# A change to a kernel

A Trainium2 kernel in raw Bass. Each change is traced through the code before it is run; then its result is given, and at the end why.

## The inputs

From the reference program:

~~~python
D_MODEL = 1024
BATCH = 1
SEQ = 128
DEPTH = 2
DEC_BATCH = 1
DEC_SEQ = 256
PAST_LEN = 128
GRID_W = 64
N_A_LAYERS = (DEPTH + 1) // 2
N_C_LAYERS = DEPTH // 2
MIX_W = D_MODEL
A_W = MIX_W // 2
HD_A = 64
H_A = A_W // HD_A
W_LORA = 64
A_LORA = 64
G_LORA = 128
A_COLS = 3 * A_W + 2 * W_LORA + 2 * A_LORA + G_LORA
B_W = MIX_W - A_W
H_B = 4
GD_B = B_W // H_B
CHUNK = 128
AB_COLS = A_COLS + 2 * B_W
CONV_W = 31
CONV_HALF = CONV_W // 2
N_KEYS = 128
N_EXPERTS = N_KEYS * N_KEYS
PEER_HEADS = 8
PEER_TOPK = 16
D_QUERY = 256
D_HALF = D_QUERY // 2
PEER_BLOCK = 128
EPS = 1e-6
LN_EPS = 1e-5
GN_EPS = 64e-5
kernel_name = 'hybrid_rwkv7_gmlp_conformer_peer_dit_step'
~~~

The reference program's inputs, by name, type and shape:

~~~text
x_prompt: float32 [1, 128, 1024]
x_sample: float32 [1, 256, 1024]
state_rwkv: float32 [1, 1, 2, 8, 64, 64]
c: float32 [1, 1024]
c_ctx: float32 [1024]
w_mod: float32 [2, 1024, 6144]
b_mod: float32 [2, 6144]
norm1: float32 [2, 1024]
norm2: float32 [2, 1024]
norm_f: float32 [1024]
w_in_ab: float32 [1, 1024, 2944]
mu_a: float32 [1, 1920]
w0: float32 [1, 2, 512]
w2: float32 [1, 2, 64, 512]
a0: float32 [1, 2, 512]
a2: float32 [1, 2, 64, 512]
g2: float32 [1, 128, 512]
k_k: float32 [1, 512]
k_a: float32 [1, 512]
r_k: float32 [1, 512]
lnx_g: float32 [1, 512]
lnx_b: float32 [1, 512]
lnv_g: float32 [1, 512]
lnv_b: float32 [1, 512]
w_s: float32 [1, 4, 128, 128]
b_s: float32 [1, 4, 128]
w_out_ab: float32 [1, 1024, 1024]
w_pw1: float32 [1, 1024, 2048]
b_pw1: float32 [1, 2048]
conv_k: float32 [1, 31, 1024]
conv_b: float32 [1, 1024]
lnc_g: float32 [1, 1024]
lnc_b: float32 [1, 1024]
w_pw2: float32 [1, 1024, 1024]
b_pw2: float32 [1, 1024]
w_query: float32 [2, 1024, 2048]
sub_keys: float32 [2, 2, 128, 128]
expert_u: float32 [2, 16384, 1024]
expert_v: float32 [2, 16384, 1024]
~~~

## The kernel

This version passes the check below. Parts that the changes do not touch are left out, as marked.

~~~python
from contextlib import ExitStack
import numpy as np
import concourse.bass as bass
from concourse import mybir
P = 128
D = 1024
DC = D // P
T_CTX, T_LAT = 128, 256
T = T_CTX + T_LAT
GROUPS = ((0, T_CTX), (T_CTX, T))
A_W = 512
HEAD = 64
NP_ = A_W // P
A_CH = 15
IN_CH = 23
CHUNK = 64
NCH = T // CHUNK
TS = T + 1
LAT0 = T_CTX + 1
CONV_W, HALO = 31, 15
# ... lines 21 to 29 stand in the diff
IN_SPLIT = 3
QT = 4
JQ = NK // QT
GRP = T // JQ
# ... lines 34 to 48 left out
SMALL = [
    ("ident", 128), ("mean_d", 128), ("iota", 128), ("zeros", 128), ("b_mod", 96), ("norm1", 16), ("norm2", 16),
    ("norm_f", 8), ("b_pw1", 16), ("conv_k", 8 * CONV_W), ("conv_b", 8), ("lnc_g", 8), ("lnc_b", 8), ("b_pw2", 8),
    ("sk", 2 * 2 * P), ("cvec", 16), ("sel", 4),
]
MIXER = [
    ("mean_p", 128), ("head_sum", 128), ("head_mean", 128), ("strict", 128), ("incl", 128), ("bands", 12 * 64),
    ("eye64", 64), ("keep", 2 * TS), ("pick", 128), ("mu", 15), ("w0", 8), ("a0", 8), ("k_k", 4), ("k_a", 4),
# ... lines 57 to 60 left out
def offsets(entries):
    at, out = 0, {}
    for name, n in entries:
        out[name] = (at, n)
        at += n
# ... lines 66 to 72 stand in the diff
    POS[_part] = _at
# ... lines 74 to 80 stand in the diff
START = [("q", j) for j in range(16)] + [("u", j) for j in range(JQ)]
N_START = len(START)
ROUTED = N_START - 3
PHASES = (
# ... lines 85 to 94 left out
        self.eng, self.sem, self.n = eng, sem, 0
# ... lines 96 to 136 left out
for _k, _d, _s in ((6, 0, 0), (7, 0, 2), (9, 1, 0)):
    for _q in range(4):
        MOD_STEP[RW_AT[(_d, "US"[_q % 2], _s + _q // 2)]] = (_k, _q)
for _k, _d, _s in ((6, 0, 2), (9, 1, 2)):
# ... lines 141 to 147 left out
def build_trunk(nc, x_t, small_d, mixer_d, w_tiles, e_u, e_v, y_t, s_new):
    ctx = ExitStack()
    with ctx:
        def sb(name, cols, dt=F32):
            return ctx.enter_context(nc.sbuf_tensor(name, [P, cols], dt))
        def sem(name):
            return ctx.enter_context(nc.semaphore(name))
        x_sb = sb("x_sb", DC * T)
        x3 = x_sb[:, :].rearrange("p (c t) -> p c t", t=T)
        ring = sb("ring", RING * D)
        small = sb("small", NSMALL)
        modv = sb("modv", 192)
        scale = sb("scale", 2 * 2 * 16)
        epsb = sb("epsb", 4)
        iota_h = sb("iota_h", P, F16)
        IN_AT = 20032
        MROW = D
        ARENA = 44096 - NMIXER - DC * T - 4
        with ExitStack() as mixers:
            h_sb = mixers.enter_context(nc.sbuf_tensor("h_sb", [P, DC * T + 4], F32))
            smallm = mixers.enter_context(nc.sbuf_tensor("smallm", [P, NMIXER], F32))
            arena = mixers.enter_context(nc.sbuf_tensor("arena", [P, ARENA], F32))
        with ExitStack() as parts:
            parts.enter_context(nc.sbuf_tensor("before_parts", [P, DC * T + 4 + NMIXER + IN_AT], F32))
            in_split = parts.enter_context(nc.sbuf_tensor("in_split", [P, IN_SPLIT * 2 * D], F32R))
            in_h = parts.enter_context(nc.sbuf_tensor("in_h", [P, 2 * DC * T], F32R))
        assert IN_AT + IN_SPLIT * 2 * D + 2 * DC * T <= ARENA - MROW
        in_hp = in_h[:, :].rearrange("p (x c t) -> p x c t", x=2, t=T)
        h3 = h_sb[:, 0:DC * T].rearrange("p (c t) -> p c t", t=T)
        split = sb("split", SPLIT * 2 * D, F32R)
# ... lines 178 to 190 left out
        bank = [halves[i // 4][:, i % 4 * 512:i % 4 * 512 + 512] for i in range(8)]
# ... lines 192 to 194 left out
        def sm(name, a=0, b=None):
            buf, at = (small, SM) if name in SM else (smallm, MX)
            o, n = at[name]
            return buf[:, o + a:o + (n if b is None else b)]
        def ar(o, n):
            assert o + n <= ARENA, (o, n)
            return arena[:, o:o + n]
# ... lines 202 to 207 stand in the diff
        tile_used = sem("split_tile_used")
        hi_ready = sem("tile_rounded")
        lo_ready = sem("tile_rest_ready")
        s_mixer = sem("mixer_consts_landed")
        row_ready = sem("mod_rows_evacuated")
# ... lines 213 to 230 left out
        mod_ready = sem("mod_scale_ready")
# ... lines 232 to 257 left out
        st_in = sem("stat_inputs")
        st_mm = sem("stat_products")
# ... lines 260 to 268 left out
        conv_act = sem("conv_activated")
        gm_norm = sem("gmlp_normed")
        out_used = sem("expert_out_added")
        res_done = sem("residual_added")
        ln_ready = sem("conv_inverse_root_ready")
        ln_spread = sem("conv_inverse_root_spread")
# ... lines 275 to 282 stand in the diff
        q_evac = sem("q_evacuated")
        s_mm = sem("scores_product")
        s_evac = sem("scores_evacuated")
        s_free = sem("scores_used")
# ... lines 287 to 298 left out
        sq3 = ar(0, 3072).rearrange("p (c t) -> p c t", t=T)
        root = ar(3072, T)
        rstd = ar(3072 + T, T)
        o = 0
        zs = ar(o, A_CH * TS).rearrange("p (c t) -> p c t", t=TS); o += A_CH * TS
        ZP = o
        zp = ar(o, A_CH * (TS + 2)).rearrange("p (c t) -> p c t", t=TS + 2)
        GM = ZP + A_CH * (TS + 2)
        gu = ar(GM, 4 * T).rearrange("p (c t) -> p c t", t=T)
        gv = ar(GM + 1536, 4 * T).rearrange("p (c t) -> p c t", t=T)
        gc = ar(GM + 3072, 4 * T).rearrange("p (c t) -> p c t", t=T)
        gs = ar(GM + 4608, 4 * T).rearrange("p (c t) -> p c t", t=T)
        gtok = ar(GM + 6144, 12 * P)
        yb = h_sb[:, 1540:1540 + 4 * T].rearrange("p (c t) -> p c t", t=T)
        kdsum = h_sb[:, 0:1540].rearrange("p (c t) -> p c t", t=TS)
        zshift = ar(GM + 7680, 2 * TS).rearrange("p (c t) -> p c t", t=TS)
        o = ZP
        def take(n):
            nonlocal o
            r = ar(o, n)
            o += n
            return r
        def c4(a):
            return a.rearrange("p (c t) -> p c t", t=TS)
# ... lines 323 to 327 left out
        xs_, us_ = ar(lt_o + 1536, 512), ar(lt_o + 1536 + 512, 512)
        tmp1, tmp2, tmp3 = (c4(ar(lt_o + i * 1540, 1540)) for i in range(3))
# ... lines 330 to 339 left out
        ya3 = ar(ZP + 1540, 4 * T)
        zc = ar(0, DC * NROW * ROWP).rearrange("p (c r t) -> p c r t", c=DC, t=ROWP)
        CO = DC * NROW * ROWP
        acc = ar(CO, DC * T).rearrange("p (c t) -> p c t", t=T)
        acq = ar(CO + 3072, DC * T).rearrange("p (c t) -> p c t", t=T)
        accs = ar(CO + 6144, DC * T).rearrange("p (c t) -> p c t", t=T)
        lroot = ar(CO + 9216 + T, T)
# ... lines 347 to 353 stand in the diff
        oh_i = hot_i[:, :].rearrange("p (s t i) -> p s t i", s=2, i=P)
        oh_j = hot_j[:, :].rearrange("p (t j) -> p t j", j=JQ)
        oh_g = hot_g[:, :].rearrange("p (t y j) -> p t y j", t=GRP, y=2)
        routeT = routes_t[:, :].rearrange("p (k t u) -> p k t u", t=T, u=2)
# ... lines 358 to 366 left out
        def take(n):
# ... lines 368 to 370 left out
            assert o <= 2 * QW
# ... lines 372 to 375 left out
        both = take(4096)
# ... lines 377 to 390 left out
        gsum = take(24).rearrange("p (b h k) -> p b h k", b=3, k=1)
        routes = take(3 * T).rearrange("p (k b x) -> p k b x", k=3, b=3)
        mrow = arena[:, ARENA - MROW:ARENA]
# ... lines 394 to 401 stand in the diff
            return bank[4 + g if g < 3 else 3]
        def norm_bufs(which):
            return ((sq3, h3, root, rstd), (psq, ph, proot, prstd), (fsq, ph, proot, prstd))[which]
        def row(a, m):
            return a[:, m, :].rearrange("p (r t) -> p r t", t=ROW)
        block = ctx.enter_context(nc.Block())
        @block.sync
        def _(sp):
            def put(n, src, free, count):
                if free is not None:
                    sp.wait_ge(free, count)
                sl = n % RING
                sp.dma_start(ring[:, sl * D:(sl + 1) * D], src).then_inc(w_land[sl], 16)
            def load(n, src):
                m = n - RING
                if m < 0:
                    put(n, src, None, 0)
                elif m < N_DENSE0:
                    put(n, src, dense_used, dense(m))
                elif m < POS["pw1"]:
                    put(n, src, lo_ready, m - N_DENSE0 + 1)
                elif m < POS["peer1"]:
                    put(n, src, dense_used, dense(m))
                else:
                    put(n, src, lo_ready, SEQ_TILES + m - POS["peer1"] + 1)
            def experts(l, wq):
                base = POS["peer%d" % l]
                E0 = SEQ_TILES * l
                for k, (kind, j) in enumerate(START):
                    load(base + k, w_tiles[wq + j] if kind == "q" else e_u[l, j])
                for first, uq, vq, _ in PHASES:
                    kinds = [(e_u, uq)] * (uq is not None) + [(e_v, vq)] * (vq is not None)
                    steps = 4 // len(kinds)
                    with sp.Fori(0, JQ // steps) as it:
                        for k in range(4):
                            src, q = kinds[k % len(kinds)]
                            j = val(it, steps, q * JQ + k // len(kinds))
                            put(base + first + k, src[l, bass.ds(j, 1), :, :].rearrange("o i d -> (o i) d"),
                                lo_ready, val(it, 4, E0 + first + k - RING + 1))
            sp.dma_start(small[:, :], small_d).then_inc(s_small, 16)
# ... lines 442 to 450 stand in the diff
                    sp.dma_start(smallm[:, half:], mixer_d[:, half:]).then_inc(s_mixer, 16)
            sp.wait_ge(rw_evV, RW_EV[RW_AT[(1, "S", 1)]][1])
            for d in range(2):
                sp.dma_start(s_new[d].rearrange("q p i -> p q i"), sm("s0", d * 256, (d + 1) * 256)
                             .rearrange("p (q i) -> p q i", i=HEAD)).then_inc(s_out, 16)
            experts(0, T_Q0)
            for n in range(POS["pw1"], POS["peer1"]):
                load(n, w_tiles[n - POS["pw1"] + T_PW1])
            experts(1, T_Q1)
            for c in range(0, DC, 2):
                sp.wait_ge(y_ready, c + 2)
                sp.dma_start(y_t.rearrange("(c p) t -> p c t", p=P)[:, c:c + 2], ph[:, c:c + 2]).then_inc(s_out, 16)
            sp.wait_ge(s_out, 16 * (2 + DC // 2))
        @block.gpsimd
        def _(pool):
            pool.memset(zp[:, :, 0:1], 0.0).then_inc(pool_init, 1)
            pool.memset(zp[:, :, T_CTX + 1:T_CTX + 2], 0.0).then_inc(pool_init, 1)
            pool.memset(zp[:, :, TS + 1:TS + 2], 0.0).then_inc(pool_init, 1)
            pool.memset(epsb[:, 0:1], EPS * (32.0 / D) ** 2).then_inc(pool_init, 1)
            pool.memset(epsb[:, 1:2], LN_EPS / 16).then_inc(pool_init, 1)
            pool.memset(epsb[:, 2:3], GN_EPS).then_inc(pool_init, 1)
            pool.memset(epsb[:, 3:4], LN_EPS * (32.0 / D) ** 2).then_inc(pool_init, 1)
            def rests(l):
                n0, e0 = POS["peer%d" % l], SEQ_TILES * l
                def rest(k, i=0):
                    r, p_ = (n0 + k) % RING, (e0 + k) % SPLIT
                    pool.wait_ge(hi_ready, val(i, 4, e0 + k + 1))
                    pool.tensor_tensor(split[:, (2 * p_ + 1) * D:(2 * p_ + 2) * D], ring[:, r * D:(r + 1) * D],
                                       split[:, 2 * p_ * D:(2 * p_ + 1) * D].bitcast(F32), ALU.subtract)\
# ... lines 480 to 487 left out
                with pool.Fori(0, POOL_TILES // 4 - 1) as it:
                    for k in range(4, 8):
                        rest(k, it)
            for m in range(IN_CH):
# ... lines 492 to 496 left out
                r, o = (POS["in"] + m) % RING * D, m % IN_SPLIT * 2 * D
                pool.wait_ge(in_hi, m + 1)
                pool.tensor_tensor(in_split[:, o + D:o + 2 * D], ring[:, r:r + D], in_split[:, o:o + D].bitcast(F32),
                                   ALU.subtract).then_inc(in_lo, 1)
# ... lines 501 to 525 stand in the diff
            def round_tile(l, e, it=None):
                n = POS["peer%d" % l] + e
                r, p_ = n % RING, (SEQ_TILES * l + e) % SPLIT
                i = 0 if it is None else it
                act.wait_ge(w_land[r], val(i, 16, 16 * (n // RING + 1)))
                act.wait_ge(tile_used, val(i, 4, SEQ_TILES * l + e + 1))
                act.activation(split[:, 2 * p_ * D:(2 * p_ + 1) * D], ring[:, r * D:(r + 1) * D], ACT.Copy)\
                   .then_inc(hi_ready, 1)
            def in_round(m):
                n = POS["in"] + m
                act.wait_ge(w_land[n % RING], 16 * (n // RING + 1))
                o = m % IN_SPLIT * 2 * D
                act.activation(in_split[:, o:o + D], ring[:, n % RING * D:(n % RING + 1) * D], ACT.Copy)\
                   .then_inc(in_hi, 1)
            def norm_act(l, which, ready=None, count=None):
                u = norm_n[0]
                norm_n[0] += 1
                sq3, h3, root = norm_bufs(which)[:3]
# ... lines 544 to 547 left out
                act.wait_ge(ss_ready, u + 1)
                act.activation(root[:, 0:TQ], bank[0][:, 0:TQ], ACT.Sqrt, bias=epsb[:, 0:1], scale=(32.0 / D) ** 2)\
                   .then_inc(rt_ready, 1)
                if (l, which) == (0, 0):
# ... lines 552 to 561 stand in the diff
                        for e in range(EARLY):
                            round_tile(l, e)
                    for c in range(DC):
                        act.wait_ge(xn_ready, DC * u + c + 1)
                        a, b = GROUPS[1]
                        act.activation(h3[:, c, a:b], sq3[:, c, a:b], ACT.Identity,
                                       scale=scale5[:, l, which, c, 1:2],
                                       bias=mod4[:, l, 24 * which + c, 1:2]).then_inc(h_ready, 1)
                        if (l, which) == (0, 0):
                            act.wait_ge(h_ready, c + 1)
                            act.activation(in_hp[:, 0, c], h3[:, c], ACT.Copy).then_inc(in_h_hi, 1)
                        if which == 1:
                            act.wait_ge(h_ready, DC * (2 * l + 1) + c + 1)
                            act.activation(hp4[:, 0, c], ph[:, c], ACT.Copy).then_inc(hi_h, 1)
# ... lines 576 to 581 left out
            for m in range(IN_CH):
                act.wait_ge(dense_used, dense(POS["in"] + m))
                if m + IN_SPLIT < IN_CH:
                    in_round(m + IN_SPLIT)
                ps = bank[m % 4]
                if m < A_CH:
                    st.mark(act.activation(zp[:, m, 1:1 + T_CTX], ps[:, 0:T_CTX], ACT.Copy))
                    act.activation(zp[:, m, 1 + LAT0:1 + TS], ps[:, T_CTX:T], ACT.Copy).then_inc(z_evac, 1)
                else:
                    dst = gu[:, m - 15, :] if m < 19 else gv[:, m - 19, :]
                    act.activation(dst, ps[:, 0:T], ACT.Copy).then_inc(z_evac, 1)
# ... lines 593 to 595 left out
            act.wait_ge(st_mm, 8)
            act.activation(gs[:, 0, :], bank[4][:, 0:T], ACT.Sqrt, bias=epsb[:, 1:2], scale=1.0 / 16).then_inc(st_rt, 1)
            for g in range(4):
                act.wait_ge(gm_t, g + 1)
                act.activation(gtok[:, g * T:(g + 1) * T], bank[g][:, 0:T], ACT.Copy).then_inc(gm_te, 1)
            mod_evac(2)
            act.wait_ge(zs_ready, A_CH)
# ... lines 603 to 607 left out
            mod_evac(3)
            act.wait_ge(kk_ss, 4)
            act.activation(tmp1[:, 0, :], bank[4][:, 0:TS], ACT.Sqrt).then_inc(kk_rt, 1)
            for d in range(2):
# ... lines 612 to 625 left out
                act.activation(rt_, tmp3, ACT.Exp, scale=-DECAY).then_inc(ex_ready, 1)
                act.activation(kt_, tmp3, ACT.Exp, scale=DECAY).then_inc(ex_ready, 1)
                act.wait_ge(lw_sum, 2 * d + 2)
                act.activation(at_, tmp1, ACT.Exp, scale=-DECAY).then_inc(ex_ready, 1)
                mod_evac((5, 8)[d])
                for j, (dd, name, g, e) in enumerate(RW_JOBS):
# ... lines 632 to 651 left out
                    if name in ("X", "U"):
                        w = 256 * len(SCAN[d][g])
                        act.activation(dst[:, 0:w], ps[:, 0:w], ACT.Copy).then_inc(rw_evA, 1)
                    else:
                        act.activation(dst, ps[:, :], ACT.Copy).then_inc(rw_evA, 1)
# ... lines 657 to 660 left out
            for p in range(4):
                act.wait_ge(st_mm, 12 + p + 1)
                act.activation(gmean[:, p, :], bank[4 + p][:, 0:TS], ACT.Sqrt, bias=epsb[:, 2:3]).then_inc(st_rt, 1)
            norm_act(0, 1, res_done, lambda c: c + 1)
            def peer_act(l):
# ... lines 666 to 668 left out
                for e, (kind, j) in enumerate(START):
                    act.wait_ge(tile_used, E0 + e + 1 + SPLIT)
                    if kind == "q":
                        if j >= 2:
                            act.wait_ge(s_mm, 16 * l + j - 1)
                        act.activation(q_sb[:, j % 2, :], bank[j % 2][:, 0:T], ACT.Copy).then_inc(q_evac, 1)
# ... lines 675 to 688 left out
                for first, uq, vq, gq_ in PHASES:
# ... lines 690 to 692 left out
                    def coef_hi(i, s):
                        v = val(i, steps, V0 + vq * JQ + s)
                        sl = s % 2
                        act.activation(cp4[:, sl, 0, :],
                                       buf4[:, vq % 2, bass.ds(val(i, steps, s), 1), :].rearrange("p o t -> p (o t)"),
                                       ACT.Copy).then_inc(chi, 1)
                    def body(i, last):
                        for s in range(steps):
                            e = first + w * s
                            if uq is not None:
# ... lines 703 to 705 left out
                                round_tile(l, e + SPLIT, it=i)
                                ub = 6 if vq is not None else (6, 5)[s % 2]
                                act.activation(buf4[:, uq % 2, bass.ds(val(i, steps, s), 1), :]
# ... lines 709 to 711 left out
                            if vq is not None:
                                if not (last and s == steps - 1):
                                    coef_hi(i, s + 1)
                                if not (last and vq == QT - 1):
                                    act.wait_ge(tile_used, val(i, 4, E0 + e + 1 + SPLIT))
                                    round_tile(l, e + SPLIT, it=i)
# ... lines 718 to 723 left out
                    with act.Fori(0, n - 1) as it:
                        body(it, False)
                    body(n - 1, True)
                for b in range(3):
                    for hf in range(2):
                        act.activation(otok[:, b, hf * 512:(hf + 1) * 512], bank[2 * b + hf][:, :], ACT.Copy)\
                           .then_inc(out_evac, 1)
            def scores(l, j):
# ... lines 732 to 734 left out
                act.activation(sc_sb[:, j % 2, :, :], bank[2 + j % 2][:, 0:T].rearrange("p (b k) -> p b k", k=P),
                               ACT.Copy).then_inc(s_evac, 1)
            peer_act(0)
            norm_act(1, 0, out_used, lambda c: 2 * c + 2)
            for m in range(8):
                act.wait_ge(dense_used, dense(POS["pw1"] + 2 * m + 1))
                act.activation(glug[:, m % 2, :], bank[2 * (m % 2) + 1][:, 0:T], ACT.Sigmoid,
                               bias=sm("b_pw1", 8 + m, 9 + m)).then_inc(glu_g, 1)
                act.wait_ge(glu_done, m + 1)
                act.activation(zc[:, m, 0, HALO + ROW:ROWP], zc[:, m, 1, HALO:2 * HALO], ACT.Copy)\
# ... lines 745 to 761 stand in the diff
            act.wait_ge(st_mm, 18)
            act.activation(lroot[:, 0:TQ], bank[5][:, 0:TQ], ACT.Sqrt, bias=epsb[:, 3:4], scale=(32.0 / D) ** 2)\
               .then_inc(st_rt, 1)
            for c in range(DC):
# ... lines 766 to 777 stand in the diff
            norm_act(0, 2, out_used, lambda c: 16 + 2 * c + 2)
        @block.tensor
        def _(pe):
            norm_n = [0]
            def landed(n):
                pe.wait_ge(w_land[n % RING], 16 * (n // RING + 1))
            def wt(n, c):
                o = (n % RING) * D + c * P
                return ring[:, o:o + P]
            def norm_pe(which=0):
                sq3 = norm_bufs(which)[0]
                u = norm_n[0]
                norm_n[0] += 1
                for c in range(DC):
                    pe.wait_ge(sq_ready, DC * u + c + 1)
                    for g in range(4):
                        mm = pe.matmul(bank[0][32 * g:32 * g + 32, 0:TQ], sm("mean_d", 0, 32),
                                       sq3[:, c, TQ * g:TQ * g + TQ], start=(c == 0), stop=(c == DC - 1),
                                       skip_group_check=True)
                mm.then_inc(ss_ready, 1)
            def norm_spread(which=0):
                rstd = norm_bufs(which)[3]
# ... lines 800 to 805 left out
            def linear(n, out, rhs, ready=None, before=0):
                landed(n)
                for c in range(DC):
                    if ready is not None:
                        pe.wait_ge(ready, before + c + 1)
                    mm = pe.matmul(out, wt(n, c), rhs[c], start=(c == 0), stop=(c == DC - 1))
                mm.then_inc(dense_used, 1)
            hs = [h3[:, c, :] for c in range(DC)]
            pe.sem_inc(tok_mm, 2)
            pe.sem_inc(tile_used, SPLIT)
            pe.wait_ge(silc_ready, 1)
            def mod_step(k, q):
# ... lines 818 to 825 stand in the diff
                    landed(POS["mod%d" % k] + c)
                for c in (2 * q, 2 * q + 1):
                    n = POS["mod%d" % k] + c
                    for hf in range(2):
                        o = (n % RING) * D + hf * 512
                        g = 32 * (hf + 2 * (c % 2))
                        mm = pe.matmul(mod_bank(k)[g:g + 2, :], sil3[:, c, :], ring[:, o:o + 512],
                                       start=False, stop=True, skip_group_check=True)
                    mm.then_inc(dense_used, 1)
# ... lines 835 to 840 stand in the diff
                    pe.wait_ge(mod_added, k)
                for c in range(8):
                    o = MOD_COL + 2 * c
                    r, hf = (k % 2) * 512 + c % 4 * P, c // 4
                    mm = pe.matmul(bank[7][:, o:o + 2], mrow[:, r:r + P], sm("sel", 2 * hf, 2 * hf + 2),
# ... lines 846 to 855 stand in the diff
                    pe.wait_ge(z_evac, m - 3)
                pe.wait_ge(in_lo, m + 1)
                for c in range(DC):
                    if m == 0:
                        pe.wait_ge(in_h_lo, c + 1)
                    for x, y in PARTS:
                        o = (m % IN_SPLIT * 2 + x) * D + c * P
                        mm = pe.matmul(bank[m % 4][:, 0:T], in_split[:, o:o + P], in_hp[:, y, c, :],
                                       start=(c == 0 and x == 0 and y == 0), stop=(c == DC - 1 and x == 1))
                mm.then_inc(dense_used, 1)
            pe.wait_ge(z_evac, IN_CH)
            pe.wait_ge(s_mixer, 32)
            for g in range(4):
                pe.matmul(bank[g][:, 0:T], sm("mean_p"), gv[:, g, :], start=True, stop=True).then_inc(st_mm, 1)
            for g in range(4):
                pe.wait_ge(act_ready, g + 1)
                pe.matmul(bank[4][32 * g:32 * g + 32, 0:T], sm("mean_p", 0, 32), gs[:, g, :], start=True, stop=True,
                          skip_group_check=True).then_inc(st_mm, 1)
            pe.wait_ge(st_in, 4)
            mod_step(2, 0)
# ... lines 876 to 879 left out
            for g in range(4):
                pe.wait_ge(gm_norm, g + 1)
                for b in range(3):
                    mm = pe.transpose(bank[g][:, b * P:(b + 1) * P], gc[:, g, b * P:(b + 1) * P], sm("ident"))
                mm.then_inc(gm_t, 1)
                if g < 3:
                    mod_step(2, g + 1)
            for g in range(4):
                pe.wait_ge(gm_te, g + 1)
                pe.matmul(half_bank(g)[:, 0:T].rearrange("p (b t) -> p b t", t=P), sm("keep", 1, 2)[0:1].to_broadcast([1, P]),
                          sm("b_s", g * P, (g + 1) * P)[0:1].unsqueeze(1).to_broadcast([1, 3, P]), start=True,
                          stop=False, skip_group_check=True)
                for b in range(3):
                    mm = pe.matmul(half_bank(g)[:, b * P:(b + 1) * P], gtok[:, g * T + b * P:g * T + (b + 1) * P],
                                   sm("w_sT", g * P, (g + 1) * P), start=False, stop=True, skip_group_check=True)
                mm.then_inc(gm_mm, 1)
                if g == 1:
                    mod_turn(2)
                if g == 2:
                    mod_step(3, 0)
            for q in range(1, 4):
                mod_step(3, q)
            pe.wait_ge(act_ready, 7)
            pe.wait_ge(gm_ev, 4)
            for p in range(4):
                pe.matmul(bank[4][32 * p:32 * p + 32, 0:TS], sm("head_sum", 48, 80), tmp2[:, p, :], start=True,
                          stop=True, skip_group_check=True).then_inc(kk_ss, 1)
            mod_turn(3)
# ... lines 908 to 913 left out
            for d in range(2):
# ... lines 915 to 943 left out
                for j, (dd, name, g, e) in enumerate(RW_JOBS):
# ... lines 945 to 959 left out
                    if name in ("X", "U", "S", "Y"):
                        s = g
                        for ci, (chain, c) in enumerate(SCAN[d][s]):
                            which = 0 if chain == "lat" else 1
# ... lines 964 to 1040 left out
            for p in range(4):
                pe.matmul(bank[p][:, 0:TS], sm("head_mean"), ysum[:, p, :], start=True, stop=True).then_inc(st_mm, 1)
            pe.wait_ge(act_ready, 8)
            for p in range(4):
                pe.matmul(bank[4 + p][:, 0:TS], sm("head_mean"), gq[:, p, :], start=True, stop=True)\
                  .then_inc(st_mm, 1)
            pe.wait_ge(sc_ready, 3)
            for p in range(4):
                pe.matmul(bank[p][:, 0:TS], sm("head_sum"), tmp0[:, p, :], start=True, stop=True).then_inc(kk_ss, 1)
# ... lines 1050 to 1059 left out
            for m in range(RING):
# ... lines 1061 to 1065 left out
                mm.then_inc(dense_used, 1)
# ... lines 1067 to 1072 left out
            def peer_pe(l):
# ... lines 1074 to 1116 left out
                for first, uq, vq, gq_ in PHASES:
# ... lines 1118 to 1147 left out
                    def values(e, sl):
                        for b in range(3):
                            for hf in range(2):
                                for x, y in PARTS:
                                    mm = pe.matmul(bank[2 * b + hf][:, :], cp4[:, sl, x, b * P:(b + 1) * P],
                                                   part(e, y, hf * 512, (hf + 1) * 512), start=False, stop=True,
                                                   skip_group_check=True)
                        mm.then_inc(tile_used, 1)
                    def body(i):
                        for s in range(steps):
# ... lines 1158 to 1172 left out
                            elif gq_ is not None:
# ... lines 1174 to 1176 left out
                    with pe.Fori(0, JQ // steps) as it:
                        body(it)
                pe.wait_ge(out_evac, 6 * l + 6)
                for c in range(DC):
                    if c >= 2:
                        pe.wait_ge(out_used, 16 * l + 2 * c - 2)
                    for b in range(3):
                        mm = pe.transpose(bank[6 + c % 2][:, b * P:(b + 1) * P], otok[:, b, c * P:(c + 1) * P],
                                          sm("ident"))
                    mm.then_inc(out_t, 1)
            peer_pe(0)
            norm_pe()
            norm_spread()
# ... lines 1190 to 1195 stand in the diff
                    if m >= 2:
# ... lines 1197 to 1209 stand in the diff
                    mm = pe.matmul(bank[5][32 * g:32 * g + 32, 0:TQ], sm("mean_d", 0, 32),
                                   acq[:, c, TQ * g:TQ * g + TQ], start=(c == 0), stop=(c == DC - 1),
                                   skip_group_check=True)
            mm.then_inc(st_mm, 1)
            pe.wait_ge(ln_ready, 1)
            for g in range(4):
# ... lines 1216 to 1229 stand in the diff
            peer_pe(1)
            norm_pe(2)
            norm_spread(2)
        @block.vector
        def _(dve):
# ... lines 1235 to 1239 left out
            def bc(ap, shape):
                return ap.to_broadcast(shape)
            def norm_inverse(which):
                root, rstd = norm_bufs(which)[2:]
# ... lines 1244 to 1246 left out
            def norm_dve(l, which):
                sq3, h3 = norm_bufs(which)[:2]
                final = which == 2
                if (l, which) != (0, 0):
                    norm_inverse(which)
# ... lines 1252 to 1257 left out
                dve.wait_ge(mod_ready, 2 * l + which + 1)
                a, b = GROUPS[0]
                first = st.n
                for c in range(DC + 1):
                    if c < DC:
                        st.mark(dve.tensor_tensor(quarters(sq3[:, c, :]), quarters(x3[:, c, :]), spread, ALU.mult))
                    if c >= 1:
                        dve.wait_ge(v_step, first + c)
                        dve.tensor_scalar(h3[:, c - 1, a:b], sq3[:, c - 1, a:b], scale5[:, l, which, c - 1, 0:1],
                                          mod4[:, l, 24 * which + c - 1, 0:1], ALU.mult, ALU.add)\
                           .then_inc(xn_ready, 1)
            def mod_add(k):
                dve.wait_ge(row_mm, k + 1)
                o = MOD_COL
                dve.tensor_tensor(modv[:, 16 * k:16 * k + 16].rearrange("p (c g) -> p c g", g=2),
                                  bank[7][:, o:o + 16].rearrange("p (c g) -> p c g", g=2),
                                  sm("b_mod", 8 * k, 8 * k + 8).unsqueeze(2).to_broadcast([P, 8, 2]), ALU.add)\
                   .then_inc(mod_added, 1)
                dve.wait_ge(mod_added, k + 1)
                l, n = k // 6, k % 6 // 3
                if k % 3 == 1:
                    dve.scalar_tensor_tensor(
                        scale5[:, l, n], mod4[:, l, 24 * n + 8:24 * n + 16], 1.0,
                        sm("norm%d" % (n + 1), 8 * l, 8 * l + 8).unsqueeze(2).to_broadcast([P, 8, 2]),
                        ALU.add, ALU.mult).then_inc(mod_ready, 1)
# ... lines 1283 to 1296 left out
            for g in range(4):
                dve.wait_ge(st_mm, g + 1)
# ... lines 1299 to 1301 left out
            for g in range(4):
                dve.wait_ge(gm_spread, g + 1)
                st.link(dve.tensor_tensor(gc[:, g, :], gc[:, g, :], spread_bank(g)[:, 0:T], ALU.mult))
                dve.tensor_scalar(gc[:, g, :], gc[:, g, :], sm("lnv_g", g, g + 1), sm("lnv_b", g, g + 1),
                                  ALU.mult, ALU.add).then_inc(gm_norm, 1)
# ... lines 1307 to 1311 left out
            dve.wait_ge(zs_ready, A_CH)
# ... lines 1313 to 1324 left out
            for d in range(2):
# ... lines 1326 to 1366 left out
                for j, (dd, name, g, e) in enumerate(RW_JOBS):
# ... lines 1368 to 1386 left out
                    elif name == "D0":
                        dve.wait_ge(lt_ready, 18 * d + g + 1)
                        st.mark(dve.tensor_tensor(grp(dm), ps3, eye, ALU.add))
                        dve.tensor_tensor(grp(dT), grp(em), eye, ALU.add).then_inc(rw_evV, 1)
                        dve.wait_ge(rw_evV, RW_EV[j][1])
                        dve.tensor_tensor(grp(em), grp(ltm), band(1), ALU.mult).then_inc(lt_ready, 1)
                    elif name[:2] == "GT":
                        lev = LEVELS.index(int(name[2:]))
                        dve.tensor_tensor(grp(dT), grp(dT), ps3, ALU.add).then_inc(rw_evV, 1)
                        if lev + 1 < len(LEVELS):
                            dve.tensor_tensor(grp(em), grp(ltm), band(lev + 2), ALU.mult).then_inc(lt_ready, 1)
                    elif name == "S":
                        s = g
                        n = len(SCAN[d][s])
                        for ci, (chain, c) in enumerate(SCAN[d][s]):
                            which = 0 if chain == "lat" else 1
# ... lines 1403 to 1436 left out
            for p in range(4):
                dve.wait_ge(st_mm, 8 + p + 1)
# ... lines 1439 to 1441 left out
            for p in range(4):
                dve.wait_ge(kk_ss, 4 + p + 1)
                dve.tensor_tensor(rt_[:, p, :], zs[:, 8 + p, :], bank[p][:, 0:TS], ALU.mult).then_inc(bonus_read, 1)
# ... lines 1445 to 1465 left out
            for m in range(8):
                dve.wait_ge(dense_used, dense(POS["out"] + m))
# ... lines 1468 to 1489 left out
            def peer_dve(l):
# ... lines 1491 to 1544 left out
                for first, uq, vq, gq_ in PHASES:
# ... lines 1546 to 1582 left out
                    def gate_half(i, s, h):
# ... lines 1584 to 1590 left out
                        dst = buf4[:, gq_ % 2, :, bass.ds(val(i, steps * GRP, s * GRP + h * GRP // 2), GRP // 2)]
                        dve.tensor_reduce(total, cols, AX, ALU.add).then_inc(sum_ready, 1)
# ... lines 1593 to 1595 left out
                    def body(i, last):
                        for s in range(steps):
# ... lines 1598 to 1611 left out
                            if gq_ is not None:
                                gb = 7 if (vq is not None) else (7, 4)[s % 2]
                                dve.wait_ge(tok_mm, val(i, steps, M0 + gq_ * JQ + s + 3))
                                dst = buf4[:, gq_ % 2, :, bass.ds(val(i, steps * GRP, s * GRP), GRP)]
# ... lines 1616 to 1630 left out
                    with dve.Fori(0, n - 1) as it:
                        body(it, False)
# ... lines 1633 to 1640 left out
            def conv(m, i, t):
                out = row((acc, accs)[t % 2], m)
                dve.wait_ge(conv_tap, val(i, TAP_ROUND, m * DVE_TAPS + t - 1))
                dve.scalar_tensor_tensor(out, zc[:, m, :, bass.ds(val(i, TAP_ROUND, t), ROW)],
# ... lines 1645 to 1654 stand in the diff
                    zc[:, m, :, HALO:HALO + ROW], bank[2 * (m % 2)][:, 0:T].rearrange("p (r t) -> p r t", t=ROW),
                    sm("b_pw1", m, m + 1), glug[:, m % 2, :].rearrange("p (r t) -> p r t", t=ROW),
                    ALU.add, ALU.mult).then_inc(glu_done, 1)
                if m >= 2:
                    conv_join(m - 2)
                dve.wait_ge(halo_done, 2 * m + 2)
                dve.tensor_scalar(row(acc, m), zc[:, m, :, 0:ROW], sm("conv_k", m, m + 1), sm("conv_b", m, m + 1),
                                  ALU.mult, ALU.add).then_inc(conv_tap, 1)
# ... lines 1663 to 1683 stand in the diff
                residual(1, 16, m, pw2t[:, m % 2, :], None).then_inc(res_done, 1)
            dve.wait_ge(res_done, 16)
            norm_dve(1, 1)
            peer_dve(1)
            dve.wait_ge(out_used, 32)
            norm_dve(0, 2)
def _constants():
    c = {}
    c["ident"] = np.eye(P)
    c["mean_d"] = np.full((P, P), 1.0 / D)
# ... lines 1694 to 1709 left out
    keep = np.ones((2, TS))
# ... lines 1711 to 1722 left out
def _tiles(w):
    n = w.shape[1] // P
    return w.reshape(DC, P, n, P).transpose(2, 1, 0, 3).reshape(n, P, D)
def kernel(**inputs):
# ... lines 1727 to 1729 left out
    sm = _constants()
# ... lines 1731 to 1739 left out
        sm[k] = _cols(a[k][0])
# ... lines 1741 to 1754 left out
    small, mixer = (np.ascontiguousarray(cc([sm[k] for k, _ in part], 1)) for part in (SMALL, MIXER))
    pw1 = _tiles(a["w_pw1"][0])
    pw1 = pw1.reshape(2, 8, P, D).transpose(1, 0, 2, 3).reshape(16, P, D)
    mod = [a["w_mod"][l].reshape(DC, P, 6, D).transpose(2, 0, 1, 3).reshape(48, P, D) for l in range(2)]
# ... lines 1759 to 1775 left out
~~~

## The check

Each version is built for the chip and then run in the instruction-level simulator with its race detector on. The run must end, and the outputs must be finite and agree with the reference within bounds. A version can fail by a data race, a semaphore race, a deadlock, NaN or inf, wrong values, a read of memory that it has not written, or a refusal by the build. The simulator fills memory that was never written with NaN and refuses most reads of bytes that still belong to an earlier tile.

## Change 1, to the kernel above

~~~diff
--- before.py
+++ after.py
@@ -21,9 +21,9 @@
 ROW = 64
 NROW = T // ROW
 ROWP = ROW + 2 * HALO
-DVE_TAPS = 19
-POOL_TAPS = CONV_W - DVE_TAPS
-TAP_STEP, TAP_ROUND = 4, 4
+DVE_TAPS = 24
+PE_TAPS = CONV_W - DVE_TAPS
+TAP_ROUND = 4
 NK = 128
 RING = 4
 SPLIT = 4
@@ -66,7 +66,8 @@
     return out, at
 SM, NSMALL = offsets(SMALL)
 MX, NMIXER = offsets(MIXER)
-STREAM = [("mod0", DC), ("mod1", DC), ("in", IN_CH)] + [("mod%d" % _k, DC) for _k in range(2, 10)] + [
+HEAD_T = 2 * DC
+STREAM = [("in", IN_CH)] + [("mod%d" % _k, DC) for _k in range(2, 10)] + [
     ("out", 8), ("peer0", SEQ_TILES), ("pw1", 16), ("mod10", DC), ("mod11", DC), ("pw2", 8), ("peer1", SEQ_TILES)]
 POS, _at = {}, 0
 for _part, _n in STREAM:
@@ -74,7 +75,7 @@
     _at += _n
 N_DENSE0 = POS["peer0"]
 N_DENSE = POS["peer1"] - SEQ_TILES
-T_Q0, T_PW1, T_Q1 = N_DENSE0, N_DENSE0 + 16, N_DENSE + 16
+T_Q0, T_PW1, T_Q1 = HEAD_T + N_DENSE0, HEAD_T + N_DENSE0 + 16, HEAD_T + N_DENSE + 16
 EARLY = 2
 def dense(n):
     return n + 1 - (SEQ_TILES if n >= POS["pw1"] else 0)
@@ -202,6 +203,8 @@
         mod4 = modv[:, :].rearrange("p (l c g) -> p l c g", l=2, g=2)
         scale5 = scale[:, :].rearrange("p (l n c g) -> p l n c g", l=2, n=2, g=2)
         s_x = sem("x_landed")
+        head_land = [sem("head_tiles_landed%d" % i) for i in range(HEAD_T // 2)]
+        head_rows = sem("head_mod_rows")
         s_small = sem("small_landed")
         w_land = [sem("w_landed%d" % i) for i in range(RING)]
         dense_used = sem("dense_tile_used")
@@ -275,8 +278,8 @@
         glu_g = sem("glu_gate_ready")
         glu_done = sem("glu_done")
         conv_tap = sem("conv_taps_added")
-        prod_ready = sem("conv_products_ready")
-        pool_tap = sem("conv_products_added")
+        diag_ready = sem("conv_diagonals_ready")
+        tap_mm = sem("conv_tap_products")
         conv_done = sem("conv_chunks_done")
         halo_done = sem("halo_done")
         pw2_ev = sem("pw2_evacuated")
@@ -347,7 +350,7 @@
         lrstd = ar(CO + 9216 + 2 * T, T)
         glug = ar(CO + 9216 + 3 * T, 2 * T).rearrange("p (c t) -> p c t", t=T)
         pw2t = ar(CO + 9216 + 5 * T, 2 * T).rearrange("p (c t) -> p c t", t=T)
-        prod = ar(CO + 9216 + 7 * T, 2 * POOL_TAPS * T).rearrange("p (s w t) -> p s w t", s=2, t=T)
+        diag = ar(CO + 9216 + 7 * T, DC * PE_TAPS * P).rearrange("p (m w c) -> p m w c", m=DC, c=P)
         buf4 = gated[:, :].rearrange("p (w j t) -> p w j t", w=2, t=T)
         def pairs(ap):
             return ap.rearrange("p t (c u) -> p t c u", u=2)
@@ -394,8 +397,19 @@
         silc = sm("cvec")
         sil3 = silc.rearrange("p (c g) -> p c g", g=2)
         nil = sm("zeros").bitcast(BF16)
+        def head_tile(i):
+            if i < 4:
+                return smallm[:, i * D:(i + 1) * D]
+            if i < 7:
+                return h_sb[:, (i - 4) * D:(i - 3) * D]
+            if i == 7:
+                return ar(3072 + 2 * T, D)
+            return ar(ZP + A_CH * (TS + 2) + (i - 8) * D, D)
+        assert ZP + A_CH * (TS + 2) + DC * D <= IN_AT
         def mod_bank(k):
-            return bank[2 + k if k < 2 else 7 if k < 10 else 6]
+            return bank[2 + k if k < 2 else 7 if k < 10 else (5, 2)[k - 10]]
+        def pw2_bank(m):
+            return bank[(4, 5, 6, 0, 1, 2, 3, 4)[m]]
         def half_bank(p):
             return bank[4 + p if p < 3 else 0]
         def spread_bank(g):
@@ -442,9 +456,11 @@
             xd = x_t.rearrange("(c p) t -> p c t", p=P)
             for c in (0, 4):
                 sp.dma_start(x3[:, c:c + 4], xd[:, c:c + 4]).then_inc(s_x, 16)
+            for i in range(HEAD_T):
+                sp.dma_start(head_tile(i), w_tiles[i]).then_inc(head_land[i // 2], 16)
             half = NMIXER // 2
             for n in range(N_DENSE0):
-                load(n, w_tiles[n])
+                load(n, w_tiles[HEAD_T + n])
                 if n == POS["in"] + 4:
                     sp.dma_start(smallm[:, 0:half], mixer_d[:, 0:half]).then_inc(s_mixer, 16)
                 if n == POS["in"] + 6:
@@ -501,25 +517,16 @@
             rests(0)
             pool.wait_ge(h_ready, 24)
             pool.memset(zc[:, :, :, :], 0.0).then_inc(pool_init, 1)
-            for m in range(DC):
-                pool.wait_ge(prod_ready, POOL_TAPS * (m + 1))
-                pr = prod[:, m % 2]
-                q = POOL_TAPS // 4
-                pool.tensor_tensor(pr[:, 0:2 * q], pr[:, 0:2 * q], pr[:, 2 * q:4 * q], ALU.add).then_inc(pool_tap, 1)
-                pool.wait_ge(pool_tap, 4 * m + 1)
-                pool.tensor_tensor(pr[:, 0:q], pr[:, 0:q], pr[:, q:2 * q], ALU.add).then_inc(pool_tap, 1)
-                pool.wait_ge(pool_tap, 4 * m + 2)
-                pool.tensor_tensor(pr[:, 0], pr[:, 0], pr[:, 1], ALU.add).then_inc(pool_tap, 1)
-                pool.wait_ge(pool_tap, 4 * m + 3)
-                pool.tensor_tensor(acq[:, m, :], pr[:, 0], pr[:, 2], ALU.add).then_inc(pool_tap, 1)
             rests(1)
         @block.scalar
         def _(act):
             st = Steps(act, a_step)
             norm_n = [0]
             def mod_evac(k):
-                act.wait_ge(dense_used, dense(POS["mod%d" % k] + 7))
-                if k >= 2:
+                if k < 2:
+                    act.wait_ge(head_rows, k + 1)
+                else:
+                    act.wait_ge(dense_used, dense(POS["mod%d" % k] + 7))
                     act.wait_ge(row_mm, k - 1)
                 act.activation(mrow[:, (k % 2) * 512:(k % 2 + 1) * 512], mod_bank(k)[:, :], ACT.Copy)\
                    .then_inc(row_ready, 1)
@@ -552,10 +559,10 @@
                     mod_evac(0)
                     mod_evac(1)
                 if which < 2:
-                    act.wait_ge(mod_ready, 2 * l + which + 1)
                     if (l, which) == (0, 0):
                         for m in range(IN_SPLIT):
                             in_round(m)
+                    act.wait_ge(mod_ready, 2 * l + which + 1)
                     if which == 1 and l == 0:
                         act.wait_ge(s_out, 32)
                     if which == 1:
@@ -745,17 +752,12 @@
                    .then_inc(halo_done, 1)
                 act.activation(zc[:, m, 1, 0:HALO], zc[:, m, 0, ROW:HALO + ROW], ACT.Copy).then_inc(halo_done, 1)
                 act.wait_ge(halo_done, 2 * m + 2)
-                if m >= 2:
-                    act.wait_ge(pool_tap, 4 * m - 4)
-                with act.Fori(0, POOL_TAPS // TAP_STEP) as it:
-                    for t in range(TAP_STEP):
-                        w = DVE_TAPS + t
-                        act.activation(prod[:, m % 2, bass.ds(it * TAP_STEP + t, 1), :].rearrange(
-                                           "p o (r t) -> p (o r) t", t=ROW),
-                                       zc[:, m, :, bass.ds(it * TAP_STEP + w, ROW)], ACT.Copy,
-                                       scale=small[:, bass.ds(it * (DC * TAP_STEP) + (SM["conv_k"][0] + DC * w + m),
-                                                              1)]).then_inc(prod_ready, 1)
+                for w in range(PE_TAPS):
+                    k = DC * (DVE_TAPS + w) + m
+                    act.activation(diag[:, m, w, :], sm("ident"), ACT.Copy, scale=sm("conv_k", k, k + 1))\
+                       .then_inc(diag_ready, 1)
             mod_evac(10)
+            mod_evac(11)
             for c in range(DC):
                 act.wait_ge(st_in, 6 + c)
                 act.activation(acq[:, c, :], accs[:, c, :], ACT.Square).then_inc(act_ready, 1)
@@ -766,12 +768,11 @@
                 act.wait_ge(st_in, 14 + c)
                 act.activation(h3[:, c, :], accs[:, c, :], ACT.Silu, scale=sm("lnc_g", c, c + 1),
                                bias=sm("lnc_b", c, c + 1)).then_inc(conv_act, 1)
-            mod_evac(11)
             for m in range(8):
                 act.wait_ge(dense_used, dense(POS["pw2"] + m))
                 if m >= 2:
                     act.wait_ge(res_done, DC + m - 1)
-                act.activation(pw2t[:, m % 2, :], bank[m % 4][:, 0:T], ACT.Identity,
+                act.activation(pw2t[:, m % 2, :], pw2_bank(m)[:, 0:T], ACT.Identity,
                                bias=sm("b_pw2", m, m + 1)).then_inc(pw2_ev, 1)
             norm_act(1, 1, res_done, lambda c: DC + c + 1)
             peer_act(1)
@@ -818,8 +819,8 @@
                 if q == 0:
                     if 2 <= k < 10:
                         pe.wait_ge(mod_added, k)
-                    elif k >= 10:
-                        pe.wait_ge(row_ready, k)
+                    elif k == 11:
+                        pe.wait_ge(glu_done, 8)
                     pe.matmul(mod_bank(k)[:, :], nil[:, 0:P], nil.unsqueeze(1).to_broadcast([P, 2, 2 * P]),
                               start=True, stop=True)
                 for c in (2 * q, 2 * q + 1):
@@ -835,6 +836,18 @@
             def mod_rows(k):
                 for q in range(4):
                     mod_step(k, q)
+            def head_mod_rows(k):
+                pe.matmul(mod_bank(k)[:, :], nil[:, 0:P], nil.unsqueeze(1).to_broadcast([P, 2, 2 * P]),
+                          start=True, stop=True)
+                for c in range(DC):
+                    if c % 2 == 0:
+                        pe.wait_ge(head_land[(DC * k + c) // 2], 32)
+                    for hf in range(2):
+                        g = 32 * (hf + 2 * (c % 2))
+                        mm = pe.matmul(mod_bank(k)[g:g + 2, :], sil3[:, c, :],
+                                       head_tile(DC * k + c)[:, hf * 512:(hf + 1) * 512],
+                                       start=False, stop=True, skip_group_check=True)
+                mm.then_inc(head_rows, 1)
             def mod_turn(k):
                 pe.wait_ge(row_ready, k + 1)
                 if k >= 1:
@@ -846,10 +859,10 @@
                                    start=True, stop=True)
                 mm.then_inc(row_mm, 1)
             norm_pe()
-            mod_rows(0)
-            mod_rows(1)
+            head_mod_rows(0)
             norm_spread()
             mod_turn(0)
+            head_mod_rows(1)
             mod_turn(1)
             for m in range(IN_CH):
                 if m >= 4:
@@ -1190,6 +1203,16 @@
             def mean(c):
                 pe.wait_ge(conv_done, c + 1)
                 return pe.matmul(bank[4][:, 0:T], sm("mean_d"), acc[:, c, :], start=(c == 0), stop=(c == DC - 1))
+            def taps(m):
+                pe.wait_ge(halo_done, 2 * m + 2)
+                pe.wait_ge(diag_ready, PE_TAPS * (m + 1))
+                if m >= 2:
+                    pe.wait_ge(conv_done, m - 1)
+                for w in range(PE_TAPS):
+                    t = DVE_TAPS + w
+                    mm = pe.matmul(bank[6 + m % 2][:, 0:T].rearrange("p (r t) -> p r t", t=ROW), diag[:, m, w, :],
+                                   zc[:, m, :, t:t + ROW], start=(w == 0), stop=(w == PE_TAPS - 1))
+                mm.then_inc(tap_mm, 1)
             pe.wait_ge(out_used, 16)
             for m in range(8):
                 for w in range(2):
@@ -1197,13 +1220,24 @@
                         pe.wait_ge(glu_done, m - 1)
                     linear(POS["pw1"] + 2 * m + w, bank[2 * (m % 2) + w][:, 0:T], hs,
                            h_ready if m == w == 0 else None, 2 * DC)
+                if m == 7:
+                    mod_step(10, 0)
+                    mod_step(10, 1)
+                if m >= 1:
+                    taps(m - 1)
                 if m >= 3:
                     mean(m - 3)
-            pe.wait_ge(glu_done, 7)
-            mod_rows(10)
-            for c in range(DC - 3, DC):
-                mm = mean(c)
-            mm.then_inc(st_mm, 1)
+            mod_step(10, 2)
+            mod_step(10, 3)
+            taps(DC - 1)
+            mod_step(11, 0)
+            mod_step(11, 1)
+            mean(5)
+            mod_step(11, 2)
+            mean(6)
+            mod_step(11, 3)
+            mean(7).then_inc(st_mm, 1)
+            mod_turn(10)
             for c in range(DC):
                 pe.wait_ge(act_ready, 9 + c)
                 for g in range(4):
@@ -1216,14 +1250,11 @@
                 mm = pe.matmul(bank[g][:, 0:TQ], sm("mean_d")[32 * g:32 * g + 32],
                                lrstd[32 * g:32 * g + 32, 0:TQ], start=True, stop=True)
             mm.then_inc(ln_spread, 1)
-            mod_turn(10)
-            mod_rows(11)
-            pe.wait_ge(conv_act, 8)
             mod_turn(11)
             for m in range(8):
-                if m >= 4:
-                    pe.wait_ge(pw2_ev, m - 3)
-                linear(POS["pw2"] + m, bank[m % 4][:, 0:T], hs)
+                if m == 7:
+                    pe.wait_ge(pw2_ev, 4)
+                linear(POS["pw2"] + m, pw2_bank(m)[:, 0:T], hs, conv_act if m == 0 else None)
             norm_pe(1)
             norm_spread(1)
             pe.wait_ge(res_done, 16)
@@ -1645,10 +1676,11 @@
                                          small[:, bass.ds(val(i, DC * TAP_ROUND, SM["conv_k"][0] + DC * t + m), 1)],
                                          out, ALU.mult, ALU.add).then_inc(conv_tap, 1)
             def conv_join(m):
-                dve.wait_ge(pool_tap, 4 * (m + 1))
+                dve.wait_ge(tap_mm, m + 1)
                 dve.wait_ge(conv_tap, DVE_TAPS * (m + 1))
                 st.link(dve.tensor_tensor(acc[:, m, :], acc[:, m, :], accs[:, m, :], ALU.add))
-                dve.tensor_tensor(acc[:, m, :], acc[:, m, :], acq[:, m, :], ALU.add).then_inc(conv_done, 1)
+                dve.tensor_tensor(acc[:, m, :], acc[:, m, :], bank[6 + m % 2][:, 0:T], ALU.add)\
+                   .then_inc(conv_done, 1)
             for m in range(DC):
                 dve.wait_ge(glu_g, m + 1)
                 dve.scalar_tensor_tensor(
@@ -1663,21 +1695,22 @@
                 dve.tensor_scalar(row(accs, m), zc[:, m, :, 1:1 + ROW], sm("conv_k", DC + m, DC + m + 1), None,
                                   ALU.mult).then_inc(conv_tap, 1)
                 conv(m, 0, 2)
-                with dve.Fori(0, (DVE_TAPS - 3) // TAP_ROUND) as it:
+                conv(m, 0, 3)
+                with dve.Fori(0, (DVE_TAPS - 4) // TAP_ROUND) as it:
                     for t in range(TAP_ROUND):
-                        conv(m, it, 3 + t)
+                        conv(m, it, 4 + t)
             conv_join(DC - 2)
             conv_join(DC - 1)
             dve.wait_ge(st_mm, 17)
             for c in range(DC):
                 dve.tensor_tensor(accs[:, c, :], acc[:, c, :], bank[4][:, 0:T], ALU.subtract).then_inc(st_in, 1)
+            mod_add(10)
             dve.wait_ge(st_in, 13)
             dve.wait_ge(st_rt, 6)
             dve.reciprocal(lrstd[:, 0:TQ], lroot[:, 0:TQ]).then_inc(ln_ready, 1)
             dve.wait_ge(ln_spread, 1)
             for c in range(DC):
                 dve.tensor_tensor(quarters(accs[:, c, :]), quarters(accs[:, c, :]), spread_ln, ALU.mult).then_inc(st_in, 1)
-            mod_add(10)
             mod_add(11)
             for m in range(8):
                 dve.wait_ge(pw2_ev, m + 1)
~~~

### Trace

1. Hunks in order.
   - Constants: `DVE_TAPS` 19→24, `PE_TAPS`=7, `TAP_STEP` gone.
   - Stream: mod0 and mod1 leave `STREAM`; `HEAD_T`=16; `T_Q0`, `T_PW1`, `T_Q1` shift.
   - Semaphores: eight `head_land`, `head_rows`, `diag_ready`, `tap_mm` in; `prod_ready`, `pool_tap` out.
   - Arena: `prod` becomes `diag`; `head_tile` overlays smallm, h_sb and arena.
   - Banks: mod10 in 5, mod11 in 2; new `pw2_bank`.
   - SP: 16 head DMAs, then `w_tiles[HEAD_T + n]`.
   - Pool: the adder block goes.
   - ACT: `mod_evac(0/1)` wait on `head_rows`; `in_round` moves up; diagonals replace products; `mod_evac(11)` moves up.
   - PE: `head_mod_rows`, `taps`, new order for mod10, mod11, means and pw2.
   - DVE: `conv_join` reads PSUM, extra `conv(m, 0, 3)`, `mod_add(10)` earlier.

2. Stream arithmetic. POS["in"] is now 0 and every later POS falls by 16. `HEAD_T + n` restores the old tile index, as do the three T_ constants. The shift of 16 is a multiple of RING=4, so slots stay put. PE no longer increments `dense_used` for the 16 head tiles, and `dense(n)` falls by 16 too: `dense(0)`=1 is met by the first input product. The counts agree.

3. Head tile bytes, in fp32 columns. Tiles 0-3: smallm 0..4096. Tiles 4-6: h_sb 0..3072. Tile 7: arena 3840..4864. Tiles 8-15: ZP=15*385=5775, plus 15*387=5805, gives 11580..19772, below IN_AT=20032. sq3, root and rstd fill 0..3840, and the three Pool memsets of `zp` lie in 5775..11580. No printed early writer overlaps. The width of smallm depends on lines 57 to 60, left out. The printed MIXER entries give about 2409, and `s0`, `w_sT`, `b_s` are each addressed for 512, giving about 3945 before the unseen low-rank weights; 4096 is very likely covered, though this cannot be summed.

4. Are head tiles overwritten before PE reads them? smallm gets mixer data after `load(4)`, which waits `dense_used >= 1`, from input product 0. PE issued both `head_mod_rows` before that, and the Trainium skill (the TensorE page) says matmuls start and complete in program order. h3 is first written after `mod_ready >= 1`, hence `row_mm` 2, after tile 15's product. Tile 7 is under zs and tiles 8-15 are under gu, gv, gc, gs, gtok and zshift; the printed evacuations into gu/gv wait for later `dense_used` counts. Closed.

5. Do head tiles land before the read? Tiles 2i and 2i+1 increment `head_land[i]` by 16 each, and PE waits 32 at each even c: k=0,c=0 index 0; k=1,c=6 index 7. Thirty-two is the full sum of both, so the DMA page's warning about partial counts of DMAs in flight does not bite. The bank is set up by a zero product with start=True over 128 partitions and 512 columns, then start=False adds. Evacuating the whole bank reads written data.

6. Start-up cycle? ACT: root, `mod_evac(0)` (head_rows 1), `mod_evac(1)` (head_rows 2), `in_round` 0..2 (only landed DMAs), then `mod_ready`. PE: rows 0, spread, turn 0 (row_ready 1), rows 1, turn 1 (row_ready 2, mod_added 1). Neither head_rows increment needs a later ACT instruction. `in_round` writes from 20032 up, clear of tile 15's end. Bank 2 (mod0) and bank 3 (mod1) are evacuated before input products m=2 and 3 because both turns wait for `row_ready`. DVE lines 1283 to 1296 are left out but not altered.

7. DVE taps. t=0,1, then 2 and 3 static, then five trips of four: 4..23. That is 24 increments a chunk. Tap 3 waits m*24+2, tap 1's completion. In the loop t=4 waits m*24+3+4i, covering the write two taps back; parity picks acc, accs, acc, accs. Last is 4*4+7=23. PE takes 24..30: 31 in all.

8. Diagonals. ACT writes ident scaled by conv_k column 8*(24+w)+m, the same layout DVE uses. out = diag.T @ zc is the per-channel product. The rhs is [P,6,64] with t at most 30, 30+64=94=ROWP; the output is 384 columns, one bank. The range is CO=4512, +9216+2688=16416, up to 23584; prod reached 25632. ACT is the writer in both versions, and each chunk has its own diagonal, so no reuse wait is needed. PE waits `diag_ready` 7(m+1) and `halo_done` 2m+2; the halo copies follow `glu_done` m+1 on ACT. The zero fill by Pool reaches PE through whichever wait protects the GLU write over those bytes, in lines not printed.

9. Tap banks. taps(m) fills bank 6+m%2; for m>=2 it waits `conv_done` m-1, i.e. join(m-2), the last reader. m=2: wait 1. m=7: wait 6. Join waits `tap_mm` m+1, and its second add has one PSUM input only. First use of 6 and 7 follows `out_used` 16. A preceding norm spread, wherever it lies, is consumed before `h_ready` 24, on which pw1's first linear waits. Closed.

10. Loop cycle? PE m=5: linears wait glu_done 4; taps(4) needs diag 35, halo 10, conv_done 3; mean(2) needs conv_done 3. join(2) runs in DVE trip 4 and needs tap_mm 3, from PE trip 3. It closes. At the end taps(7) needs conv_done 6, join(5) in DVE trip 7; join(6) needs tap_mm 7, issued in PE trip 7; mean(7) needs join(7) and tap_mm 8. No cycle.

11. mod10/mod11. Bank 5's evacuation under out_evac is already waited for, and the norm spread over it is consumed before `h_ready` 24, on which pw1's first linear waits. mod_step(11,0) waits `glu_done` 8: bank 2 held pw1 m=7, read by that GLU. `dense_used` increments keep stream order: pw1, mod10, mod11, pw2. evac(10) needs row_mm 9 and evac(11) row_mm 10, both from earlier turns. Is bank 7 free at mod_turn(10)? mean(7) waits conv_done 8, so join(7) has read taps(7). mod_turn(11) waits mod_added 11, given by the moved `mod_add(10)`, which DVE reaches without needing the variance. The variance write to bank 5 waits act_ready 9, after both evacuations on ACT's FIFO.

12. LayerNorm and pw2. Spread writes banks 0-3 after ln_ready, behind evac(11) on ACT, so bank 2 is free. pw2 m=0 takes bank 4 after conv_act 1, later than all subtractions on DVE; it then waits up to conv_act 8, so st_in 21 and all reads of banks 0-3 are done. m=1 bank 5: ACT root read already. m=2 bank 6: join(6) done. m=3..6 take 0,1,2,3 once. m=7 reuses bank 4, waiting pw2_ev 4 where 1 suffices. ACT reads `pw2_bank(m)`, the same list. norm_pe(1) in bank 0 follows squares issued after every evacuation.

13. Removed Pool block. acq is now first written by the ACT squares, after st_in 6+c. `rests(1)` may reach its wait sooner, but each rest waits `hi_ready`, given by ACT after `tile_used`. Waits on pool_tap and prod_ready are all gone from the diff's lines.

14. Weighing: no fault is found. The riskiest access is the mixer DMA over head tiles 0-3 in smallm, closed by `dense_used >= dense(0)` behind in-order PE; next is taps(m) over its bank, closed by `pe.wait_ge(conv_done, m - 1)`. What remains is the unprinted smallm width and hidden early writers. The forecast is a pass.

Verdict before the run: it passes the check (chance of passing: 87 in 100).

### Result

The version passed the check. It also gave the right result on a Trainium2 chip.

## Why change 1 passed

A near version failed with a data race:

~~~text
PsumBankConflict: PSUM bank conflict (core 0): PE WRITE(banks0) and the earlier DVE READ(banks0) both use PSUM bank 0, partitions 0-31, and nothing orders them: the earlier instruction is DVE instruction #2192 and engine PE is only synchronized with DVE instructions through #2185.
Prior Instruction I-16100 : DVE TensorTensor out=[dt.float32@arena_set+13344:[[35519, 128], [1, 384]]] in=[dt.float32@arena_set+13344:[[35519, 128], [1, 384]], dt.float32@banks0_set:[[2048, 128], [512, 4], [1, 96]]] op=AluOpType.mult  update:S[stat_inputs]++1
[cut]
~~~

From that version to this one:

~~~diff
--- before.py
+++ after.py
@@ -409,4 +409,6 @@
         def mod_bank(k):
             return bank[2 + k if k < 2 else 7 if k < 10 else (5, 2)[k - 10]]
+        def pw2_bank(m):
+            return bank[(4, 5, 6, 0, 1, 2, 3, 4)[m]]
         def half_bank(p):
             return bank[4 + p if p < 3 else 0]
@@ -771,5 +773,5 @@
                 if m >= 2:
                     act.wait_ge(res_done, DC + m - 1)
-                act.activation(pw2t[:, m % 2, :], bank[m % 4][:, 0:T], ACT.Identity,
+                act.activation(pw2t[:, m % 2, :], pw2_bank(m)[:, 0:T], ACT.Identity,
                                bias=sm("b_pw2", m, m + 1)).then_inc(pw2_ev, 1)
             norm_act(1, 1, res_done, lambda c: DC + c + 1)
@@ -1251,7 +1253,7 @@
             mod_turn(11)
             for m in range(8):
-                if m >= 4:
-                    pe.wait_ge(pw2_ev, m - 3)
-                linear(POS["pw2"] + m, bank[m % 4][:, 0:T], hs, conv_act if m == 0 else None)
+                if m == 7:
+                    pe.wait_ge(pw2_ev, 4)
+                linear(POS["pw2"] + m, pw2_bank(m)[:, 0:T], hs, conv_act if m == 0 else None)
             norm_pe(1)
             norm_spread(1)
~~~

The tightest place is the start of pw2. `spread_ln` occupies banks 0 to 3 and all eight DVE multiplies read it. This change drops the standalone `pe.wait_ge(conv_act, 8)`, and `linear` now waits `conv_act` c+1 before input chunk c. Its first product therefore needs only `conv_act` 1, i.e. `st_in` 14, the first multiply. The map `bank[(4, 5, 6, 0, 1, 2, 3, 4)[m]]` sends that product to bank 4, whose subtraction reads ended at `st_in` 13. Banks 0 to 3 are taken from m=3, after m=0 has waited for `conv_act` 8, hence `st_in` 21.

The near version used `bank[m % 4]` with the same early wait, so m=0 wrote bank 0 after one multiply. The message fits. Its output offset 13344 is accs chunk 7 (10656 + 7*384), and #2192 minus #2185 is 7, the distance from the first multiply to the last. The rule, given by the message and the Trainium skill's PSUM page, is that two engines may not touch one bank and quadrant unordered. Reuse of bank 4 at m=7 is ordered by `pe.wait_ge(pw2_ev, 4)`, and ACT reads through the same `pw2_bank(m)`.

The trace in hindsight. The forecast was right. Step 12 decided it: it takes bank 4 after `conv_act` 1, then `conv_act` 8 and `st_in` 21 before banks 0 to 3, which is exactly what the near version lacked. The conclusions that the forecast rests on held. One clause in step 8 is wrong: it names ACT as the writer in both versions, but the removed Pool block also wrote `prod` in place. Nothing hangs on this, since Pool does not touch `diag`. Step 14 ranked the mixer DMA and the taps banks as riskiest and did not name pw2. Step 3 guessed the smallm width. The message's arena row of 35519 gives NMIXER = 41020 - 35519 = 5501, so the 4096 columns fit. Steps 3, 6 and 8 rested partly on left-out lines (early writers, DVE's start, the wait behind Pool's zero fill); the pass settles these for the checker, and the right chip result agrees.

To carry over. When one wait for a full count becomes a wait per chunk, check that the first product's PSUM bank has no reader left among the later chunks, and that the banks those readers use are taken only after the full count has been met.
